# A change to a kernel

A Trainium2 kernel in raw Bass. Each change is traced through the code before it is run; then its result is given, and at the end why.

## The inputs

From the reference program:

~~~python
D_MODEL = 1024
BATCH = 1
SEQ = 256
DEPTH = 2
GRID_W = 64
Q_BLOCK = 128
EPS = 1e-6
MIN_FORGET = 1e-20
A_HEADS = 6
A_KV_HEADS = 2
A_GROUP = A_HEADS // A_KV_HEADS
A_HEAD_DIM = 64
A_AXIS_DIM = A_HEAD_DIM // 2
ROPE_THETA = 10000.0
A_WIDTH = A_HEADS * A_HEAD_DIM
A_KV_WIDTH = A_KV_HEADS * A_HEAD_DIM
B_HEADS = 4
B_HEAD_DIM = 48
B_V_DIM = 2 * B_HEAD_DIM
B_QK_WIDTH = B_HEADS * 2 * B_HEAD_DIM
B_WIDTH = B_HEADS * B_V_DIM
C_HEADS = 4
C_KEY_DIM = 64
C_VAL_DIM = 64
C_KEY_WIDTH = C_HEADS * C_KEY_DIM
C_VAL_WIDTH = C_HEADS * C_VAL_DIM
C_CHUNK = 16
D_MIX = A_WIDTH + B_WIDTH + C_VAL_WIDTH
IN_SPLITS = (A_WIDTH, A_KV_WIDTH, A_KV_WIDTH,
             B_QK_WIDTH, B_QK_WIDTH, B_WIDTH,
             C_KEY_WIDTH, C_KEY_WIDTH, C_KEY_WIDTH, C_VAL_WIDTH, C_VAL_WIDTH)
IN_COLS = A_WIDTH + 2 * A_KV_WIDTH + 2 * B_QK_WIDTH + B_WIDTH + 3 * C_KEY_WIDTH + 2 * C_VAL_WIDTH
D_FF = 2816
CONV_W = 3
HEAD_DIM = 64
D_MIX_2 = D_MODEL
D_FF_2 = 2752
NEG_INF = -1e30
def setup_inputs(seed=0):
    out = dict(first_inputs(seed))
    for name, value in second_inputs(seed + 1).items():
        if name != "x":
            out[name + "_2"] = value
    return out
def setup_inputs(seed=0):
    import zlib
    import numpy as np
    out = dict(_drawn_inputs(seed))
    spreads = {}
    factors = {'a_q_norm': 8.0,
     'a_k_norm': 8.0,
     'b_q_norm': 4.32,
     'b_k_norm': 4.499,
     'b_sub_norm': 4.035,
     'c_lb_logits': 3.246,
     'c_out_norm': 6.294,
     'conv_b': 3.641,
     'ev_conv_b_2': 4.69,
     'ev_ln_g_2': 3.803,
     'ev_ln_b_2': 22.419,
     'ev_q_norm_g_2': 8.0,
     'ev_k_norm_g_2': 8.0,
     'ev_sinks_2': 200.0,
     'od_q_norm_g_2': 8.0,
     'od_k_norm_g_2': 8.0,
     'od_pool_scale_2': 9.214}
    for name, (base, spread) in spreads.items():
        noise = np.random.default_rng([zlib.crc32(name.encode()), seed]).standard_normal(out[name].shape)
        drawn = base * np.exp(spread * noise) if base else spread * noise
        out[name] = __import__('jax').numpy.asarray(drawn.astype(out[name].dtype))
    for name, factor in factors.items():
        out[name] = (out[name] * factor).astype(out[name].dtype)
    return out
~~~

## The kernel

This version passes the check below. Parts that the changes do not touch are left out, as marked.

~~~python
import math
import numpy as np
P = 128
D = 1024
SEQ = 256
DC = D // P
FC = 22
KD = FC // 2
RING = 4
EPS = 1e-6
LOWEST = -3.0e38
PHASES = [("mix1", 0), ("ffn1", 0), ("mix1", 1), ("ffn1", 1), ("ffn2", 0), ("even", 0),
          ("ffn2", 1), ("ffn2", 2), ("odd", 0), ("ffn2", 3)]
IN_UNITS = {"mix1": 26, "even": 14, "odd": 16}
UNITS = {"mix1": 26 + 8, "even": 14 + 8, "odd": 16 + 8, "ffn1": 2 * FC + 16, "ffn2": 2 * FC - 1 + 16}
# ... lines 16 to 29 left out
ROW_LAM, ROW_SUB, ROW_CON, ROW_SINK, NROW = 0, 384, 384 + 768, 384 + 768 + 512, 384 + 768 + 512 + 8
# ... lines 31 to 70 left out
def build_program(nc, xin, wa, wb, prm_d, row_d, const_d, bias_d, mask_d, pw_d, out):
# ... lines 72 to 77 left out
    NPH = len(PHASES)
    U0 = [sum(UNITS[k] for k, _ in PHASES[:n]) for n in range(NPH + 1)]
    NU = U0[-1]
    is_mix = [k in IN_UNITS for k, _ in PHASES]
# ... lines 82 to 89 left out
    with ctx:
        def sb(name, shape, dt=f32, c=ctx):
            return c.enter_context(nc.sbuf_tensor(name, shape, dt))
        def sem(name):
            return ctx.enter_context(nc.semaphore(name))
        raw = sb("raw", [P, RING, KD * P])
        wh = sb("wh", [P, RING, KD * P], r32)
        wl = sb("wl", [P, RING, KD * P], r32)
        x = sb("x", [P, DC * SEQ])
        hx = sb("hx", [P, 2, DC * SEQ], r32)
        hh, hl = hx[:, 0, :], hx[:, 1, :]
        mx = sb("mx", [P, 2, DC * SEQ], r32)
        mh, ml = mx[:, 0, :], mx[:, 1, :]
# ... lines 103 to 108 left out
        sq = sb("sq", [P, 2 * SEQ])
        acc = sb("acc", [P, SEQ])
# ... lines 111 to 132 left out
        gb = [ctx.enter_context(nc.psum_tensor(f"gb{n}", [P, 512], f32)) for n in range(4)]
        mb = [ctx.enter_context(nc.psum_tensor(f"mb{n}", [P, 512], f32)) for n in range(4)]
        atf = at[:, :, :, :].rearrange("p a b c -> p (a b c)")
# ... lines 136 to 149 left out
        def mc(buf, c, n=1):
            return buf[:, c * SEQ:(c + n) * SEQ]
# ... lines 152 to 166 left out
        s_sqx = sem("x_chunk_squared")
        s_hi, s_lo, s_pe = sem("w_hi_ready"), sem("w_lo_ready"), sem("unit_multiplied")
# ... lines 169 to 171 left out
        s_acc, s_ss, s_lg = sem("squares_summed"), sem("x_sum_ready"), sem("x_log_ready")
# ... lines 173 to 176 left out
        s_ko = sem("out_chunk_multiplied")
        s_eps, s_ini, s_inie = sem("eps_set"), sem("start_values"), sem("start_exps")
        NAMES = ("qk_squared qk_sums qk_log qk_rsd qk_normed v_transposed v_tokens scores maxima exps "
                 "probs probs_turned probsT attn_out mix_hi mix_lo").split()
        OWN = {"mix1": ("rotated roped attn_copied mix_psum mix_sbuf gate_sigs gates_ready k_packed level_scores diag_copied level_copied totals q_up k_up stats "
                        "stats_log stats_rsd c_copied").split(),
               "even": "sigmoids diagonals operands taps_multiplied convolved ln_operand ln_sum ln_log ln_rsd ln_out ln_sig".split(), "odd": ["mix_psum", "pooled"]}
        M = {n: {w: sem(f"{k}{l}_{w}") for w in NAMES + OWN[k]}
             for n, (k, l) in enumerate(PHASES) if k in IN_UNITS}
        def norm_gain(n):
            kind, l = PHASES[n]
            return {"mix1": ("n1", 8 * l), "ffn1": ("nf", 8 * l), "even": ("n2", 8), "odd": ("n2", 32),
                    "ffn2": ("n2", 8 * (0, 2, 3, 5)[l % 4])}[kind]
        def qk_groups(kind, l):
            if kind == "mix1":
# ... lines 192 to 196 left out
        V_GROUPS = {"mix1": [(M1_AV, 1, 0), (M1_CG, 2, 768), (M1_CV, 2, 512), (M1_BV, 2, 128), (M1_BV + 2, 1, 384)],
                    "even": [(8, 1, 0)], "odd": [(0, 2, 0), (2, 2, 256)]}
        def heads(kind):
            if kind == "mix1":
# ... lines 201 to 203 left out
                              -(2.0 ** (-2.0 * (h + 1))) * 48 ** 0.5, 128 + 96 * h, 96, None, 0, h=h) for h in range(4)])
            if kind == "even":
                return [Head([(10 + c, 9, 64 * g)], 64, 1.0, 64 * g, 64, 4 + c, 64 * g, sink=c + 4 * g)
                        for c in range(4) for g in range(2)]
            return [Head([(4 + 2 * (h // 2), 5 + 2 * (h // 2), 64 * (h % 2))], 64, 1.0, 64 * h, 64, h // 2, 64 * (h % 2), cnt=True)
# ... lines 209 to 214 stand in the diff
        W = {"mix1": [(1, "sqr", 0), (2, "sum", 0), (2, "norm", 0), (3, "sqr", 1), (4, "sum", 1), (4, "norm", 1),
                      (5, "rotate", 0), (5, "rope", 0), (6, "turn", 0), (7, "rotate", 1), (7, "rope", 1),
                      (9, "attn", 0), (10, "attn", 1), (11, "attn", 2), (12, "attn", 3), (13, "attn", 4), (13, "gates", 0),
                      (14, "attn", 5), (16, "level", 0), (17, "turn", 1), (17, "level", 1), (18, "turn", 2),
                      (18, "level", 2), (19, "level", 3), (19, "turn", 3), (20, "level", 4), (20, "turn", 4), (20, "sqr", 2),
# ... lines 220 to 228 stand in the diff
                      (7, "conv", 9), (8, "taps", 3), (8, "conv", 10), (8, "diag", 4), (9, "turn", 0), (9, "convolved", 0),
                      (9, "conv", 11), (9, "diag", 5), (10, "diag", 6), (11, "sqr", 0), (11, "diag", 7), (12, "sum", 0),
                      (12, "norm", 0), (12, "sqr", 1), (12, "taps", 4), (13, "attn", 0), (13, "sum", 1), (13, "norm", 1),
                      (13, "sqr", 2), (13, "taps", 5), (14, "attn", 1), (14, "sum", 2), (14, "norm", 2), (14, "attn", 2),
                      (14, "taps", 6), (14, "attn", 3), (14, "taps", 7), (14, "attn", 4), (14, "convolved", 1),
                      (14, "attn", 5), (14, "ln", 0), (14, "ln", 1), (14, "attn", 6), (14, "ln", 2), (14, "attn", 7),
                      (14, "attn", 8), (14, "kout", 0), (14, "ln", 3), (14, "attn", 9), (14, "ln", 4),
                      (14, "kout", 1), (14, "attn", 10), (14, "ln", 5), (14, "ksplit", 0), (14, "attn", 11), (14, "ksplit", 1)],
             "odd": [(2, "turn", 0), (4, "turn", 1), (5, "sqr", 0), (6, "sum", 0), (6, "norm", 0), (7, "sqr", 1), (8, "sum", 1),
                     (8, "norm", 1), (8, "attn", 0), (9, "sqr", 2), (9, "attn", 1), (10, "sum", 2), (10, "norm", 2),
                     (10, "attn", 2), (11, "sqr", 3), (11, "attn", 3), (12, "sum", 3), (12, "norm", 3), (12, "attn", 4),
                     (13, "attn", 5), (14, "attn", 6), (14, "pool", 0), (15, "attn", 7), (15, "pool", 1), (16, "attn", 8),
                     (16, "kout", 0), (16, "pool", 2), (16, "attn", 9), (16, "kout", 1), (16, "pool", 3), (16, "ksplit", 0),
                     (16, "attn", 10), (16, "kout", 2), (16, "ksplit", 1), (16, "attn", 11), (16, "ksplit", 2)]}
        def outputs(kind, what, t):
            if what == "attn":
# ... lines 245 to 248 left out
            return {"post": 3, "pool": 1}.get(what, 0)
# ... lines 250 to 257 left out
        def sums_of(o):
            return gb[o % 4][:, o // 4 * SEQ:(o // 4 + 1) * SEQ]
        INIT_STEP = 8
        def bank_of(kind, u):
            if kind == "even":
                return u % 3
            return u % 4 if kind != "mix1" or u < 13 else u % 2
        def taps_of(part):
            return range(8 * part, min(31, 8 * part + 8))
        def freed_by(kind, u):
            return max([v + 1 for v in range(u) if bank_of(kind, v) == bank_of(kind, u)] + [0])
# ... lines 269 to 274 left out
        def placed(kind, what):
            return sum(w == what for _, w, _ in W[kind])
        K0 = [(DC - 1) * sum(is_mix[:n]) for n in range(NPH)]
# ... lines 278 to 281 left out
        def _(sp):
# ... lines 283 to 294 left out
            def load(i, slot, src, width):
                if not isinstance(i, int) or i >= RING:
                    sp.wait_ge(s_lo, i - (RING - 1))
                sp.dma_start(raw[:, slot, 0:width], src).then_inc(s_raw[slot], 16)
            for n, (kind, l) in enumerate(PHASES):
                if is_mix[n]:
# ... lines 301 to 303 left out
                    for u in range(UNITS[kind]):
                        i = U0[n] + u
# ... lines 306 to 308 left out
                else:
                    with sp.Fori(0, UP[kind] // 4) as it:
                        for j in range(4):
                            i = U0[n] + j
                            load(it * 4 + i, i % RING, AP(wa.tensor, it * (4 * P * DC * P) + (na + j) * (P * DC * P),
                                                          [[DC * P, P], [1, DC * P]]), DC * P)
                    for u in range(UP[kind] // 4 * 4, UP[kind]):
                        load(U0[n] + u, (U0[n] + u) % RING, wa[na + u, :, :], DC * P)
                    na += UP[kind]
                    with sp.Fori(0, 4) as it:
                        for j in range(4):
                            i = U0[n] + UP[kind] + j
# ... lines 321 to 323 left out
            for c in range(DC):
                sp.wait_ge(s_xo, DC * (NPH - 1) + c + 1)
# ... lines 326 to 328 left out
        def _(pool):
            steps = [0]
            def link(ins):
                steps[0] += 1
                ins.then_inc(s_pch, 1)
                pool.wait_ge(s_pch, steps[0])
            nc.gpsimd.memset(gs[:, :, :], 0.0).then_inc(s_eps, 1)
            nc.gpsimd.memset(eps[:, :], EPS).then_inc(s_eps, 1)
            def norm(n):
                for c in range(DC):
                    pool.wait_ge(s_xo, DC * (n - 1) + c + 1)
                    xc = x[:, c * SEQ:(c + 1) * SEQ]
# ... lines 341 to 348 stand in the diff
                            ins.then_inc(s_acc, 1)
            def square(m, n, g, group):
                c, gains, _ = group
                w = len(gains) * SEQ
                pool.wait_ge(s_y, Y0[n] + c + len(gains))
                if g >= 1:
                    pool.wait_ge(m["qk_normed"], g)
                nc.gpsimd.tensor_tensor(sq[:, 0:w], yc(c, len(gains)), yc(c, len(gains)), ALU.mult).then_inc(m["qk_squared"], 1)
            def key_level(m, b):
# ... lines 358 to 366 left out
                for hp in range(2):
                    kv = view(kk[:, hp, 0, 0:1], [[2 * w, nblk // 2], [SEQ + w, 2], [1, w]])
                    tot = view(src[:, 3 * hp + 1, 1:2], [[2, nblk // 2], [step - 1, 2], [0, w]])
                    ins = nc.gpsimd.tensor_tensor(kv, kv, tot, ALU.mult)
                ins.then_inc(m["k_up"], 1)
# ... lines 372 to 379 left out
            def pool_chunk(m, c, n):
# ... lines 381 to 385 left out
                link(nc.gpsimd.tensor_copy(qqf[:, 8:8 + SEQ], yc(12 + c)))
                for k in range(c + 1):
                    a, b = bufs[k % 2], bufs[(k + 1) % 2]
                    link(nc.gpsimd.tensor_tensor(b[:, 8:8 + SEQ], a[:, 8:8 + SEQ], a[:, 8 - 2 ** k:8 - 2 ** k + SEQ], ALU.add))
                p, sums = atf[:, c * SEQ:(c + 1) * SEQ], bufs[(c + 1) % 2]
                nc.gpsimd.tensor_tensor(p[:, 0:16], sums[:, 8:24], con[:, C_INV + 16 * c:C_INV + 16 * (c + 1)], ALU.mult)
                inv = con[:, C_INV + 16 * c + 15:C_INV + 16 * c + 16]
                link(nc.gpsimd.tensor_tensor(p[:, 16:SEQ], sums[:, 24:8 + SEQ], view(inv, [[0, SEQ - 16]]), ALU.mult))
                nc.gpsimd.tensor_tensor(p, p, yc(12 + c), ALU.subtract).then_inc(m["pooled"], 1)
            for n, (kind, l) in enumerate(PHASES):
                if n:
                    norm(n)
                if is_mix[n]:
                    for _, what, g in W[kind]:
                        if what == "sqr":
                            square(M[n], n, g, qk_groups(kind, l)[g])
# ... lines 402 to 420 left out
        def _(act):
            def split(i, slot, nt, loaded):
                act.wait_ge(s_raw[slot], loaded)
                if not isinstance(i, int) or i >= RING:
                    act.wait_ge(s_pe, i - (RING - 1))
                nc.scalar.activation(wh[:, slot, 0:nt * P], raw[:, slot, 0:nt * P], ACT.Copy).then_inc(s_hi, 1)
            def split_next(i):
                if i < NU:
                    split(i, i % RING, k_tiles(i), 16 * (i // RING + 1))
            def gain_hi(n, c):
                if n < NPH:
                    if n:
                        act.wait_ge(s_xo, c + (DC * (n - 1) + 1))
                    gain, g0 = norm_gain(n)
                    g = PRM[gain] + g0
                    if isinstance(c, int):
                        part, at0 = slice(c * SEQ, (c + 1) * SEQ), slice(g + c, g + c + 1)
# ... lines 438 to 447 stand in the diff
                nc.scalar.activation(rstd[:, :], rstd[:, :], ACT.Exp, scale=-0.5).then_inc(s_rs, 1)
            def softmax_exp(m, hs, t):
                h = hs[t]
                for k in range(len(h.rows)):
                    r = row0(hs, t) + k
# ... lines 453 to 455 left out
                    for qt in range(2):
# ... lines 457 to 460 left out
                        ins = nc.scalar.activation(pr[:, r % 6, cs], src, ACT.Exp, bias=small[:, o:o + 1], scale=h.d ** -0.5,
                                                   accum_out=acc_out)
                    if h.sink is not None:
                        for qt in range(2):
                            o = 2 * (r % 4) + qt
                            ins = nc.scalar.activation(small[:, 24 + o:25 + o], row[:, ROW_SINK + h.sink:ROW_SINK + h.sink + 1],
                                                       ACT.Exp, bias=small[:, o:o + 1])
                    ins.then_inc(m["exps"], 1)
            def pack_keys(m, v):
# ... lines 470 to 476 left out
                for hp in range(2):
                    ins = nc.scalar.activation(kc[v % 2][:, hp, :].rearrange("p (a b c) -> p a b c", b=2, c=w),
                                               view(kk[:, hp, 0, 0:1], [[2 * w, SEQ // (2 * w)], [SEQ + w, 2], [1, w]]),
                                               ACT.Copy)
                ins.then_inc(m["k_packed"], 1)
# ... lines 482 to 502 left out
            def do(what, g, m, n, kind, l):
                if what == "sum":
# ... lines 505 to 507 left out
                    nc.scalar.activation(sq[:, 0:w], MISC[:, 0:w], ACT.Ln, bias=eps[:, 0:1], scale=1.0 / d).then_inc(m["qk_log"], 1)
                    act.wait_ge(m["qk_log"], g + 1)
                    nc.scalar.activation(sq[:, 0:w], sq[:, 0:w], ACT.Exp, scale=-0.5).then_inc(m["qk_rsd"], 1)
# ... lines 511 to 516 left out
                elif what == "gates":
                    act.wait_ge(s_y, Y0[n] + M1_CG + 2)
                    nc.scalar.activation(atf[:, 0:8 * SEQ], yc(M1_CQ, 8), ACT.Sigmoid).then_inc(m["gate_sigs"], 1)
                    roots()
                elif what == "level":
                    if g == 0:
                        pack_keys(m, 1)
                        act.wait_ge(m["level_scores"], 1)
                        for b in range(2):
                            nc.scalar.activation(square_blocks(b), level_bank(gb[2 + b]), ACT.Copy).then_inc(m["diag_copied"], 1)
                    elif g < NL:
                        pack_keys(m, g + 1)
                    elif g == NL + 1:
                        act.wait_ge(m["level_scores"], NL + 2)
                        for b in range(2):
                            nc.scalar.activation(cross_blocks(b), level_bank(gb[2 + b]), ACT.Copy).then_inc(m["diag_copied"], 1)
                elif what == "cout":
                    act.wait_ge(m["mix_psum"], 1)
                    nc.scalar.activation(tmo[:, :, 384:640], pair(gb[2][:, :]), ACT.Copy).then_inc(m["c_copied"], 1)
                elif what == "post":
# ... lines 537 to 540 left out
                    for k, (c, w) in enumerate([(3, 2), (5, 2), (7, 1)]):
                        act.wait_ge(m["mix_psum"], k + 2)
                        nc.scalar.activation(mc(mh, c, w), mb[(0, 1, 3)[k]][:, 0:w * SEQ], ACT.Copy).then_inc(m["mix_hi"], 1)
                elif what == "sig":
                    act.wait_ge(s_y, Y0[n] + 2 * g + 2)
                    nc.scalar.activation(yc(2 * g + 1), yc(2 * g + 1), ACT.Sigmoid).then_inc(m["sigmoids"], 1)
                    if g == 3:
                        roots()
# ... lines 549 to 554 left out
                elif what == "convolved":
                    c = 2 * g + 1
                    act.wait_ge(m["taps_multiplied"], 4 * g + 4)
                    nc.scalar.activation(yc(2 * c), gb[3][:, 0:SEQ], ACT.Identity, bias=col("ecb", c)).then_inc(m["convolved"], 1)
# ... lines 559 to 563 left out
                elif what == "ln" and g == 4:
# ... lines 565 to 567 left out
                    for c in range(4):
                        act.wait_ge(m["ln_sig"], c + 1)
                        nc.scalar.activation(mc(mh, c), yc(2 * c + 1), ACT.Copy).then_inc(m["mix_hi"], 1)
                elif what == "ksplit":
                    split_next(U0[n] + IN_UNITS[kind] + g + RING)
                elif what == "pool":
                    act.wait_ge(m["mix_psum"], g + 1)
                    nc.scalar.activation(mc(mh, 4 + g), MISC[:, 0:SEQ], ACT.Copy, scale=col("ps", g)).then_inc(m["mix_hi"], 1)
            def mixer(n, kind, l):
                m, nin = M[n], IN_UNITS[kind]
                for u in range(nin + 1):
                    if u < nin:
                        split_next(U0[n] + u + RING)
                    if n == 0 and u == INIT_STEP:
                        act.wait_ge(s_ini, 1)
                        nc.scalar.activation(par[:, 8:16], par[:, 0:8], ACT.Exp).then_inc(s_inie, 1)
                    for what, g in plan(kind, u):
                        do(what, g, m, n, kind, l)
                for r in range(placed(kind, "ksplit"), LATE):
# ... lines 587 to 594 stand in the diff
                    p, i = it * 2 + (F + j), it * 4 + (U + 2 * j)
                    def ahead(k):
                        if last:
                            split_next(i + k + RING)
                        else:
                            b = U + 2 * j + k + RING
# ... lines 601 to 603 left out
                    if both:
                        act.wait_ge(s_pe, i + 1)
                        nc.scalar.activation(low[0:HALF, j, 0, :], gb[2 * j][0:HALF, SEQ:2 * SEQ], ACT.Copy).then_inc(s_gl, 1)
                        nc.scalar.activation(low[HALF:P, j, 1, :], gb[2 * j][HALF:P, SEQ:2 * SEQ], ACT.Copy).then_inc(s_vl, 1)
# ... lines 608 to 613 left out
                    if not conv:
                        act.wait_ge(s_pe, i + 1)
                        nc.scalar.activation(low[:, j, 0, :], gb[2 * j][:, SEQ:2 * SEQ], ACT.Copy).then_inc(s_gl, 1)
# ... lines 617 to 629 left out
                    act.wait_ge(s_pe, i + 2)
                    nc.scalar.activation(low[:, j, 1, :], gb[2 * j + 1][:, SEQ:2 * SEQ], ACT.Copy).then_inc(s_vl, 1)
# ... lines 632 to 669 left out
            for c in range(DC):
                nc.scalar.activation(mc(atf, c), mc(x, c), ACT.Square).then_inc(s_sqx, 1)
# ... lines 672 to 680 left out
        def _(dve):
            steps = [0]
            def link(ins):
                steps[0] += 1
                ins.then_inc(s_dch, 1)
                dve.wait_ge(s_dch, steps[0])
            def link_second(ins):
                steps[0] += 1
                ins.then_inc(s_dch, 1)
                dve.wait_ge(s_dch, steps[0] - 1)
            def split(i, slot, nt):
                dve.wait_ge(s_hi, i + 1)
                nc.vector.tensor_tensor(wl[:, slot, 0:nt * P], raw[:, slot, 0:nt * P], wh[:, slot, 0:nt * P].bitcast(f32),
                                        ALU.subtract).then_inc(s_lo, 1)
            def split_next(i):
                if i < NU:
                    split(i, i % RING, k_tiles(i))
            def gain_lo(n, c):
                if n < NPH:
# ... lines 700 to 706 left out
                    nc.vector.scalar_tensor_tensor(out=hl[:, part], in0=x[:, part], scalar=prm[:, at0],
                                                   in1=hh[:, part].bitcast(f32), op0=ALU.mult, op1=ALU.subtract).then_inc(s_hl, 1)
# ... lines 709 to 739 left out
            def norm(n):
                dve.wait_ge(s_rs, n + 1)
            def head_norm(m, g, kind, l):
                c, gains, _ = qk_groups(kind, l)[g]
                dve.wait_ge(m["qk_rsd"], g + 1)
                for k, (name, at0) in enumerate(gains):
                    gain = col(name, at0) if name != "bq" else bqs[:, 4 * l + (c - M1_B) // 2:4 * l + (c - M1_B) // 2 + 1]
                    ins = nc.vector.scalar_tensor_tensor(out=yc(c + k), in0=yc(c + k), scalar=gain,
                                                         in1=sq[:, k * SEQ:(k + 1) * SEQ], op0=ALU.mult, op1=ALU.mult)
                ins.then_inc(m["qk_normed"], 1)
            def rope(m, g):
# ... lines 751 to 756 left out
                nc.vector.tensor_tensor(yv, yv, tmp, ALU.add).then_inc(m["roped"], 1)
# ... lines 758 to 775 left out
            def convolve(m, c, part):
# ... lines 777 to 790 left out
                if part == 3:
                    nc.vector.tensor_tensor(val, val, gate, ALU.add).then_inc(m["ln_operand"], 1)
# ... lines 793 to 797 left out
            def layer_norm(m, g):
# ... lines 799 to 811 left out
                elif g == 5:
                    done = before("even", "ln", 4)
                    for c in range(4):
                        dve.wait_ge(m["mix_hi"], done + c + 1)
                        nc.vector.tensor_tensor(mc(ml, c), yc(2 * c + 1), mc(mh, c).bitcast(f32), ALU.subtract).then_inc(m["mix_lo"], 1)
# ... lines 817 to 869 left out
            def level(m, v):
# ... lines 871 to 875 left out
                for k in range(2):
                    nc.vector.copy_predicated(square_blocks(k), view(msk[:, b, 0:1], [[0, 2], [0, 2], [1, P]]),
                                              level_bank(gb[2 + k])).then_inc(m["level_copied"], 1)
                if b >= 1:
                    dve.wait_ge(m["totals"], b)
                for hp in range(2):
                    qv = view(qq[:, hp, 0, 0:1], [[2 * w, nblk // 2], [SEQ + w, 2], [1, w]])
                    tot = view(src[:, 3 * hp, 1:2], [[2, nblk // 2], [src.shape[-1] - 1, 2], [0, w]])
                    ins = nc.vector.tensor_tensor(qv, qv, tot, ALU.mult)
                ins.then_inc(m["q_up"], 1)
            def attention(m, kind, hs, t, l):
# ... lines 887 to 890 left out
                if outputs(kind, "attn", t):
                    j = (t - 4) // 2
                    c = hs[t - 4].chunk
                    dve.wait_ge(m["mix_hi"], before(kind, "attn", t) + 1)
                    nc.vector.tensor_tensor(mc(ml, c), mb[3][:, (j % 2) * SEQ:(j % 2 + 1) * SEQ],
                                            mc(mh, c).bitcast(f32), ALU.subtract).then_inc(m["mix_lo"], 1)
            def out_norms(m, l):
# ... lines 898 to 923 left out
                for g, (c, w) in enumerate([(3, 2), (5, 2), (7, 1)]):
                    dve.wait_ge(m["mix_hi"], done + g + 1)
                    nc.vector.tensor_tensor(mc(ml, c, w), mb[(0, 1, 3)[g]][:, 0:w * SEQ],
                                            mc(mh, c, w).bitcast(f32), ALU.subtract).then_inc(m["mix_lo"], 1)
            def do(what, g, m, n, kind, l):
                if what == "norm":
# ... lines 930 to 938 left out
                elif what == "attn":
# ... lines 940 to 942 left out
                elif what == "post":
# ... lines 944 to 946 left out
                elif what == "ksplit":
                    split_next(U0[n] + IN_UNITS[kind] + g + RING)
                elif what == "pool":
                    dve.wait_ge(m["mix_hi"], before(kind, "pool", g) + 1)
                    nc.vector.scalar_tensor_tensor(out=mc(ml, 4 + g), in0=MISC[:, 0:SEQ], scalar=col("ps", g),
                                                   in1=mc(mh, 4 + g).bitcast(f32), op0=ALU.mult, op1=ALU.subtract).then_inc(m["mix_lo"], 1)
            def mixer(n, kind, l):
                m, nin = M[n], IN_UNITS[kind]
                dve.wait_ge(s_tab, T0[n])
                for u in range(nin + 1):
                    if u < nin:
                        dve.wait_ge(s_pe, U0[n] + u + 1)
                        nc.vector.tensor_tensor(yc(u), gb[bank_of(kind, u)][:, 0:SEQ], rstd[:, :], ALU.mult).then_inc(s_y, 1)
                        split_next(U0[n] + u + RING)
# ... lines 961 to 964 left out
                for r in range(placed(kind, "ksplit"), LATE):
                    split_next(U0[n] + nin + r + RING)
                for o in range(DC + 1):
                    if o < DC - 1:
                        dve.wait_ge(s_ko, K0[n] + o + 1)
                    elif o == DC - 1:
                        dve.wait_ge(s_pe, U0[n + 1])
                    if o < DC:
                        xc = x[:, o * SEQ:(o + 1) * SEQ]
# ... lines 974 to 981 stand in the diff
                    p, i = it * 2 + (F + j), it * 4 + (U + 2 * j)
                    val, t = gb[2 * j + 1], tap[:, j, :]
                    def ahead(k):
                        if last:
                            split_next(i + k + RING)
# ... lines 987 to 989 left out
                    if both:
                        gate, t = gs[0:HALF, j, 1:SEQ + 1], tap[0:HALF, j, :]
                        dve.wait_ge(s_gl, it * 2 + (B0[n] + j + 1))
                        nc.vector.tensor_tensor(gate, gb[2 * j][0:HALF, 0:SEQ], low[0:HALF, j, 0, :], ALU.add).then_inc(s_gadd, 1)
# ... lines 994 to 998 left out
                        nc.vector.tensor_tensor(gu[0:HALF, j, :], gb[2 * j][HALF:P, 0:SEQ], low[HALF:P, j, 1, :],
                                                ALU.add).then_inc(s_vadd, 1)
# ... lines 1001 to 1005 left out
                    if not conv:
                        dve.wait_ge(s_gl, it * 2 + (B0[n] + j + 1))
                        nc.vector.tensor_tensor(gate, gb[2 * j][:, 0:SEQ], low[:, j, 0, :], ALU.add).then_inc(s_gadd, 1)
# ... lines 1009 to 1011 left out
                    else:
                        dve.wait_ge(s_pe, i + 1)
                        nc.vector.tensor_tensor(gate, gb[2 * j][:, 0:SEQ], rstd[:, :], ALU.mult).then_inc(s_gs, 1)
# ... lines 1015 to 1017 left out
                        nc.vector.scalar_tensor_tensor(out=t, in0=gs[:, j, 0:SEQ], scalar=w0, in1=t,
                                                       op0=ALU.mult, op1=ALU.add).then_inc(s_c1, 1)
                        dve.wait_ge(s_c1, it * 2 + (C + j + 1))
                        nc.vector.scalar_tensor_tensor(out=t, in0=gs[:, j, 2:SEQ + 2], scalar=w2, in1=t,
                                                       op0=ALU.mult, op1=ALU.add).then_inc(s_conv, 1)
# ... lines 1023 to 1026 left out
                    nc.vector.tensor_tensor(gu[:, j, :], val[:, 0:SEQ], low[:, j, 1, :], ALU.add).then_inc(s_vadd, 1)
# ... lines 1028 to 1031 left out
                def down(it, j, last):
# ... lines 1033 to 1039 left out
                    dve.wait_ge(s_pe, it * 4 + (b + 2))
                    xc = x[:, ds(it * (2 * SEQ) + j * SEQ, SEQ)]
                    nc.vector.scalar_tensor_tensor(out=xc, in0=gb[j][:, 0:SEQ], scalar=1.0 if conv else 0.5, in1=xc,
                                                   op0=ALU.mult, op1=ALU.add).then_inc(s_xa, 1)
                    dve.wait_ge(s_xa, it * 2 + (X0[n] + j + 1))
                    nc.vector.scalar_tensor_tensor(out=xc, in0=gb[j][:, SEQ:2 * SEQ], scalar=1.0 if conv else 0.5, in1=xc,
                                                   op0=ALU.mult, op1=ALU.add).then_inc(s_xo, 1)
# ... lines 1047 to 1072 left out
            for n, (kind, l) in enumerate(PHASES):
                norm(n)
                if is_mix[n]:
# ... lines 1076 to 1079 left out
        def _(pe):
            def tiles(i, slot, bank, nt, rhs_h, rhs_l, start, stop, ready=None):
                pe.wait_ge(s_lo, i + 1)
                for k in range(nt):
                    if ready is not None:
                        ready(k)
                    a, b = wh[:, slot, k * P:(k + 1) * P], wl[:, slot, k * P:(k + 1) * P]
                    nc.tensor.matmul(bank, a, rhs_h(k), start=start and k == 0, stop=False)
                    nc.tensor.matmul(bank, a, rhs_l(k), start=False, stop=False)
                    last = nc.tensor.matmul(bank, b, rhs_h(k), start=False, stop=stop and k == nt - 1)
                last.then_inc(s_pe, 1)
            def joined(i, slot, bank, nt, both, high, start, stop, ready=None):
                pe.wait_ge(s_lo, i + 1)
                for k in range(nt):
                    if ready is not None:
                        ready(k)
                    a, b = wh[:, slot, k * P:(k + 1) * P], wl[:, slot, k * P:(k + 1) * P]
                    if k < nt - 1:
                        nc.tensor.matmul(bank[:, :], a, both(k), start=start and k == 0, stop=False)
                        nc.tensor.matmul(bank[:, 0:SEQ], b, high(k), start=False, stop=False)
                    else:
                        nc.tensor.matmul(bank[:, 0:SEQ], b, high(k), start=False, stop=False)
                        last = nc.tensor.matmul(bank[:, :], a, both(k), start=False, stop=stop)
                last.then_inc(s_pe, 1)
            def norm(n):
                if n == 0:
                    pe.wait_ge(s_one, 16)
                    for c in range(DC):
                        pe.wait_ge(s_sqx, c + 1)
                        last = nc.tensor.matmul(MISC[:, 0:SEQ], ones, mc(atf, c), start=c == 0, stop=c == DC - 1)
                    last.then_inc(s_ss, 1)
                    return
                pe.wait_ge(s_acc, n)
                nc.tensor.matmul(MISC[:, 0:SEQ], ones, acc[:, :], start=True, stop=True).then_inc(s_ss, 1)
            def both_h(k):
                return view(mc(hh, k), [[DC * SEQ, 2], [1, SEQ]])
            def first_unit(n):
                i = U0[n]
                if n:
                    pe.wait_ge(s_xo, DC * n - 1)
                def ready(k):
                    pe.wait_ge(s_hl, DC * n + k + 1)
                if PHASES[n][0] == "ffn2":
# ... lines 1123 to 1129 stand in the diff
                    pe.wait_ge(*reader[0])
                reader[0] = (sem, value)
            def level(m, v, n):
                if v == 0:
                    pe.wait_ge(m["gates_ready"], 1)
                    pe.wait_ge(s_y, Y0[n] + 13)
# ... lines 1136 to 1145 left out
                for i in range(2):
                    for h in range(4):
                        hp, b0 = h // 2, 64 * (h % 2)
                        part = slice(b0, b0 + 64)
                        o = gb[2 + h % 2][:, (2 * hp + i) * P:(2 * hp + i + 1) * P]
# ... lines 1151 to 1164 left out
            def scores(m, kind, l, hs, t):
                need = max(group_of(kind, l, c) for qc, kc_, _ in hs[t].rows for c in (qc, kc_))
                pe.wait_ge(m["qk_normed"], need + 1)
                if kind == "mix1":
# ... lines 1169 to 1188 left out
            def attend(m, kind, hs, t):
                h = hs[t]
                groups = V_GROUPS[kind]
                pe.wait_ge(m["v_tokens"], 1 if kind == "mix1" and h.chunk is not None else len(groups))
# ... lines 1193 to 1203 left out
                else:
                    j = t // 2
                    if j >= 1 and t % 2 == 0:
                        pe.wait_ge(m["mix_lo"], before(kind, "attn", 2 * j + 3) + 1)
# ... lines 1208 to 1211 left out
            def do(what, g, m, n, kind, l):
                if what == "sum":
# ... lines 1214 to 1216 left out
                    nc.tensor.matmul(MISC[:, 0:w], con[:, C_BLK:C_BLK + P], sq[:, 0:w], start=True, stop=True).then_inc(m["qk_sums"], 1)
# ... lines 1218 to 1242 left out
                elif what == "cout":
# ... lines 1244 to 1246 left out
                    for tile in range(2):
                        for h in range(4):
                            for s in range(2):
                                last = nc.tensor.matmul(gb[2][:, tile * SEQ + 64 * h:tile * SEQ + 64 * (h + 1)],
# ... lines 1251 to 1253 left out
                elif what == "post":
                    pe.wait_ge(m["mix_sbuf"], 1)
                    pe.wait_ge(s_y, Y0[n] + IN_UNITS[kind])
# ... lines 1257 to 1263 left out
                elif what == "taps":
# ... lines 1265 to 1269 left out
                    for k in taps_of(g % 4):
                        last = nc.tensor.matmul(gb[3][:, 0:SEQ], dg[:, k, :], operand[c][:, k:k + SEQ], start=k == 0, stop=k == 30)
# ... lines 1272 to 1284 left out
                    last.then_inc(m["ln_sum"], 1)
                elif what == "kout":
                    out_rows(m, n, kind, g)
                elif what == "pool":
                    pe.wait_ge(m["pooled"], g + 1)
                    take_misc(m["mix_lo"], before(kind, "pool", g) + 1)
# ... lines 1291 to 1305 stand in the diff
                    pe.wait_ge(s_y, Y0[n] + IN_UNITS[kind])
# ... lines 1307 to 1314 stand in the diff
                for u in range(nin + 1):
                    i = U0[n] + u
                    if u == 0:
                        first_unit(n)
# ... lines 1319 to 1325 stand in the diff
                    out_rows(m, n, kind, r)
                for r in range(LATE, DC):
                    operands_of(m, n, kind, r)
                for o in range(DC):
# ... lines 1330 to 1340 stand in the diff
                    for k in range(units):
                        i = it * 4 + (U + 2 * j + k)
                        if first and j + k == 0:
                            first_unit(n)
                            continue
                        if not first and k == 0:
                            pe.wait_ge(s_gu, it * 2 + (F + j - 1))
                        slot, bank = (U + 2 * j + k) % RING, gb[2 * j + k]
# ... lines 1349 to 1355 stand in the diff
                    for j in range(2):
                        up(it, j, False)
                for p in range(UP[kind] // 4 * 2, FC):
                    up(p // 2, p % 2, False, min(2, UP[kind] - 2 * p))
                def down(it, j, first):
                    for k in range(2):
                        b = U + UP[kind] + 2 * j + k
                        if not first and k == 0:
                            pe.wait_ge(s_xo, it * 2 + (DC * n + j - 1))
                        joined(it * 4 + b, b % RING, gb[j], KD,
                               lambda c: view(mc(guh, k * KD + c), [[FC * SEQ, 2], [1, SEQ]]),
                               lambda c: mc(guh, k * KD + c), k == 0, k == 1,
                               (lambda c: pe.wait_ge(s_gul, F + k * KD + c + 1)) if first and j == 0 else None)
# ... lines 1369 to 1374 left out
            for n, (kind, l) in enumerate(PHASES):
                if is_mix[n]:
# ... lines 1377 to 1379 left out
def units_of(w):
    k, n = w.shape
    return w.reshape(k // P, P, n // P, P).transpose(2, 1, 0, 3).reshape(n // P, P, k)
def up_units(gate, val):
    whole = gate.shape[1] // P * P
    g, v = units_of(gate[:, :whole]), units_of(val[:, :whole])
    units = np.stack([g, v], 1).reshape(2 * g.shape[0], P, -1)
    if whole < gate.shape[1]:
        units = np.concatenate([units, units_of(np.concatenate([gate[:, whole:], val[:, whole:]], 1))], 0)
    return units
def down_units(w):
# ... lines 1391 to 1397 stand in the diff
    return np.concatenate([a, np.zeros(shape, a.dtype)], axis)
def per_chunk(v):
    return v.reshape(-1, P).T
def kernel(**inputs):
    import concourse.bacc as _bacc
    from concourse import mybir as _mybir
    from concourse.bass_utils import run_bass_kernel_spmd as _run
    a = {k: np.asarray(v) for k, v in inputs.items()}
    ff = FC * P
    def m1_columns(w):
        c = np.split(w, np.cumsum([384, 128, 128, 384, 384, 384, 256, 256, 256, 256]), axis=1)
        aq, ak, av, bq, bk, bv, cq, cf, cb, cv, cg = c
        aq = aq.reshape(D, 2, 3, 64).transpose(0, 2, 1, 3).reshape(D, 384)
        bq, bk = (pad_to(t.reshape(D, 8, 48), 64, 2).reshape(D, 512) for t in (bq, bk))
        bqk = np.stack([bq.reshape(D, 4, P), bk.reshape(D, 4, P)], 2).reshape(D, 1024)
        return np.concatenate([aq, ak, av, cq, cf, cb, cg, cv, bv, bqk], 1)
    def m1_rows(w):
        return np.concatenate([w[:384].reshape(2, 3, 64, D).transpose(1, 0, 2, 3).reshape(384, D), w[384:]], 0)
    def ev_columns(w):
        val, gate, q, k, v = np.split(w, np.cumsum([512, 512, 512, 128]), axis=1)
        q = q.reshape(D, 2, 4, 64).transpose(0, 2, 1, 3).reshape(D, 512)
        vg = np.stack([val.reshape(D, 4, P), gate.reshape(D, 4, P)], 2).reshape(D, 1024)
        return np.concatenate([vg, v, k, q], 1)
    def od_columns(w):
        q, k, v, u = np.split(w, 4, axis=1)
        qk = np.stack([q.reshape(D, 4, P), k.reshape(D, 4, P)], 2).reshape(D, 1024)
        return np.concatenate([v, qk, u], 1)
    def ev_rows(w):
        return np.concatenate([w[:512], w[512:].reshape(2, 4, 64, D).transpose(1, 0, 2, 3).reshape(512, D)], 0)
    wa, wb = [], []
    for kind, l in PHASES:
        if kind == "mix1":
# ... lines 1430 to 1432 left out
        elif kind == "odd":
# ... lines 1434 to 1441 left out
    def both_heads(g):
        return np.concatenate([g, g])[:, None]
# ... lines 1444 to 1456 left out
    ins = {
# ... lines 1458 to 1461 left out
    ins = {f"in_{k}": np.ascontiguousarray(v) for k, v in ins.items()}
# ... lines 1463 to 1469 left out
~~~

## The check

Each version is built for the chip and then run in the instruction-level simulator with its race detector on. The run must end, and the outputs must be finite and agree with the reference within bounds. A version can fail by a data race, a semaphore race, a deadlock, NaN or inf, wrong values, a read of memory that it has not written, or a refusal by the build. The simulator fills memory that was never written with NaN and refuses most reads of bytes that still belong to an earlier tile.

## Change 1, to the kernel above

~~~diff
--- before.py
+++ after.py
@@ -209,6 +209,11 @@
                     for h in range(8)]
         OUT_CHUNKS = {"mix1": [0, 1, 2, 3, 4, 5, 6, 7], "even": [4, 5, 6, 0, 1, 2, 3, 7], "odd": [0, 4, 1, 5, 6, 2, 7, 3]}
         LATE = DC - 3
+        SUM_AT = 4
+        LATE_ROWS = DC - LATE
+        SPLIT_BEHIND = {3: LATE, 6: LATE + 1, 7: LATE + 2}
+        ACT_SQUARES = (1, 3, 5, 7)
+        SQ0 = [DC + len(ACT_SQUARES) * sum(is_mix[:n - 1]) if n else 0 for n in range(NPH)]
         def row0(hs, t):
             return sum(len(h.rows) for h in hs[:t])
         NL = len(LEVELS)
@@ -220,9 +225,7 @@
                       (21, "level", 5), (21, "sum", 2), (21, "norm", 2), (22, "level", 6), (22, "sqr", 3), (23, "level", 7),
                       (23, "sum", 3), (23, "attn", 6), (23, "norm", 3), (24, "level", 8), (24, "sqr", 4), (25, "sum", 4),
                       (25, "norm", 4), (25, "attn", 7), (25, "sqr", 5), (26, "cout", 0), (26, "sum", 5), (26, "norm", 5)] +
-                     [(26, "attn", t) for t in range(8, 12)] +
-                     [(26, "kout", 0), (26, "attn", 12), (26, "attn", 13), (26, "ksplit", 0), (26, "kout", 1), (26, "kout", 2),
-                      (26, "post", 0)],
+                     [(26, "attn", t) for t in range(8, 14)] + [(26, "kout", 0), (26, "kout", 1), (26, "kout", 2), (26, "post", 0)],
              "even": [(1, "sig", 0), (1, "diag", 0), (2, "conv", 0), (2, "diag", 1), (3, "sig", 1), (3, "operand", 0),
                       (3, "conv", 1), (3, "diag", 2), (4, "conv", 2), (4, "diag", 3), (5, "sig", 2), (5, "taps", 0),
                       (5, "conv", 3), (6, "taps", 1), (6, "conv", 8), (7, "sig", 3), (7, "taps", 2), (7, "operand", 1),
@@ -341,8 +344,13 @@
                     if c == 0:
                         link(nc.gpsimd.tensor_tensor(acc[:, :], xc, xc, ALU.mult))
                     else:
-                        link(nc.gpsimd.tensor_tensor(sq[:, 0:SEQ], xc, xc, ALU.mult))
-                        ins = nc.gpsimd.tensor_tensor(acc[:, :], acc[:, :], sq[:, 0:SEQ], ALU.add)
+                        square = sq[:, 0:SEQ]
+                        if is_mix[n - 1] and c in ACT_SQUARES:
+                            pool.wait_ge(s_sqx, SQ0[n] + ACT_SQUARES.index(c) + 1)
+                            square = mc(atf, c)
+                        else:
+                            link(nc.gpsimd.tensor_tensor(square, xc, xc, ALU.mult))
+                        ins = nc.gpsimd.tensor_tensor(acc[:, :], acc[:, :], square, ALU.add)
                         if c < DC - 1:
                             link(ins)
                         else:
@@ -438,10 +446,14 @@
                     else:
                         part, at0 = ds(c * SEQ, SEQ), ds(c + g, 1)
                     nc.scalar.activation(hh[:, part], x[:, part], ACT.Copy, scale=prm[:, at0]).then_inc(s_hh, 1)
+            def square_x(n, c):
+                if n < NPH and c in ACT_SQUARES:
+                    nc.scalar.activation(mc(atf, c), x[:, c * SEQ:(c + 1) * SEQ], ACT.Square).then_inc(s_sqx, 1)
             def roots():
                 nc.scalar.preload_act_table_set("natural_log_exp_and_others")
             def norm(n):
-                roots()
+                if n == 0 or PHASES[n - 1][0] not in ("mix1", "odd"):
+                    roots()
                 act.wait_ge(s_ss, n + 1)
                 nc.scalar.activation(rstd[:, :], MISC[:, 0:SEQ], ACT.Ln, bias=eps[:, 0:1], scale=1.0 / D).then_inc(s_lg, 1)
                 act.wait_ge(s_lg, n + 1)
@@ -587,8 +599,9 @@
                     split_next(U0[n] + nin + r + RING)
                 for o in range(DC):
                     gain_hi(n + 1, o)
-                for r in range(LATE, DC):
-                    split_next(U0[n] + nin + r + RING)
+                    square_x(n + 1, o)
+                    if o in SPLIT_BEHIND:
+                        split_next(U0[n] + nin + SPLIT_BEHIND[o] + RING)
             def feed_forward(n, kind, l):
                 F, C, U, conv = F0[n], G0[n], U0[n], kind == "ffn1"
                 def up(it, j, last, both=False):
@@ -974,8 +987,8 @@
                         nc.vector.tensor_tensor(xc, sums_of(o), xc, ALU.add).then_inc(s_xo, 1)
                     if o >= 1:
                         gain_lo(n + 1, o - 1)
-                for r in range(LATE, DC):
-                    split_next(U0[n] + nin + r + RING)
+                        if o - 1 in SPLIT_BEHIND:
+                            split_next(U0[n] + nin + SPLIT_BEHIND[o - 1] + RING)
             def feed_forward(n, kind, l):
                 F, C, U, conv = F0[n], G0[n], U0[n], kind == "ffn1"
                 def up(it, j, last, both=False):
@@ -1123,7 +1136,10 @@
                     joined(i, i % RING, gb[0], DC, both_h, lambda k: mc(hh, k), True, True, ready)
                 else:
                     tiles(i, i % RING, gb[0][:, 0:SEQ], DC, lambda k: mc(hh, k), lambda k: mc(hl, k), True, True, ready)
-                norm(n)
+                if n == 0:
+                    norm(n)
+            def sum_within(n):
+                return lambda k: norm(n) if k == SUM_AT else None
             reader = [None]
             def take_misc(sem, value):
                 if reader[0] is not None:
@@ -1291,15 +1307,22 @@
                     nc.tensor.matmul(MISC[:, 0:SEQ], poolw[:, g, :], atf[:, g * SEQ:(g + 1) * SEQ], start=True,
                                      stop=True).then_inc(m["mix_psum"], 1)
             def operands_of(m, n, kind, r):
-                pe.wait_ge(s_lo, U0[n] + IN_UNITS[kind] + r + 1)
                 pe.wait_ge(m["mix_lo"], (4, 4, 5, 5, 6)[r - 3] if kind == "mix1" and r >= 3 else r + 1)
             def out_block(n, kind, r, o):
-                c, slot = OUT_CHUNKS[kind][r], (U0[n] + IN_UNITS[kind] + r) % RING
-                a, b = wh[:, slot, o * P:(o + 1) * P], wl[:, slot, o * P:(o + 1) * P]
+                k = (o * LATE_ROWS + r - LATE) % DC if r >= LATE else o
+                unit = LATE + (o * LATE_ROWS + r - LATE) // DC if r >= LATE else r
+                c, slot = OUT_CHUNKS[kind][r], (U0[n] + IN_UNITS[kind] + unit) % RING
+                if k == 0:
+                    pe.wait_ge(s_lo, U0[n] + IN_UNITS[kind] + unit + 1)
+                a, b = wh[:, slot, k * P:(k + 1) * P], wl[:, slot, k * P:(k + 1) * P]
                 bank = sums_of(o)
                 nc.tensor.matmul(bank, a, mc(mh, c), start=r == 0 and o < 4, stop=False, skip_group_check=True)
                 nc.tensor.matmul(bank, a, mc(ml, c), start=False, stop=False, skip_group_check=True)
-                return nc.tensor.matmul(bank, b, mc(mh, c), start=False, stop=r == DC - 1, skip_group_check=True)
+                last = nc.tensor.matmul(bank, b, mc(mh, c), start=False, stop=r == DC - 1, skip_group_check=True)
+                if k == DC - 1:
+                    last.then_inc(s_pe, 1)
+                elif r == DC - 1:
+                    last.then_inc(s_ko, 1)
             def out_rows(m, n, kind, r):
                 operands_of(m, n, kind, r)
                 if r == 0:
@@ -1307,8 +1330,7 @@
                     if kind == "mix1":
                         pe.wait_ge(m["c_copied"], 1)
                 for o in range(DC):
-                    last = out_block(n, kind, r, o)
-                last.then_inc(s_pe, 1)
+                    out_block(n, kind, r, o)
             def mixer(n, kind, l):
                 m, nin = M[n], IN_UNITS[kind]
                 reader[0] = (s_lg, n + 1)
@@ -1319,7 +1341,8 @@
                     elif u < nin:
                         if freed_by(kind, u):
                             pe.wait_ge(s_y, Y0[n] + freed_by(kind, u))
-                        tiles(i, i % RING, gb[bank_of(kind, u)][:, 0:SEQ], DC, lambda k: mc(hh, k), lambda k: mc(hl, k), True, True)
+                        tiles(i, i % RING, gb[bank_of(kind, u)][:, 0:SEQ], DC, lambda k: mc(hh, k), lambda k: mc(hl, k), True, True,
+                              sum_within(n) if n and u == 1 else None)
                     for what, g in plan(kind, u):
                         do(what, g, m, n, kind, l)
                 for r in range(placed(kind, "kout"), LATE):
@@ -1330,11 +1353,7 @@
                     if o >= 4:
                         pe.wait_ge(s_xo, DC * n + o - 3)
                     for r in range(LATE, DC):
-                        last = out_block(n, kind, r, o)
-                        if o == DC - 1:
-                            last.then_inc(s_pe, 1)
-                        elif r == DC - 1:
-                            last.then_inc(s_ko, 1)
+                        out_block(n, kind, r, o)
             def feed_forward(n, kind, l):
                 F, U = F0[n], U0[n]
                 def up(it, j, first, units=2):
@@ -1349,7 +1368,8 @@
                         if kind == "ffn1" and k == 0:
                             tiles(i, slot, bank[:, 0:SEQ], DC, lambda c: mc(hh, c), lambda c: mc(hl, c), True, True)
                         else:
-                            joined(i, slot, bank, DC, both_h, lambda c: mc(hh, c), True, True)
+                            joined(i, slot, bank, DC, both_h, lambda c: mc(hh, c), True, True,
+                                   sum_within(n) if first and j == 0 else None)
                 for j in range(2):
                     up(0, j, True)
                 with pe.Fori(1, UP[kind] // 4) as it:
@@ -1391,7 +1411,9 @@
     u = units_of(w)
     return u.reshape(DC, P, 2, KD * P).transpose(0, 2, 1, 3).reshape(2 * DC, P, KD * P)
 def row_units(w, order):
-    return w.reshape(DC, P, D)[order]
+    r = w.reshape(DC, P, DC, P)[order]
+    late = r[DC - 3:].transpose(2, 0, 1, 3).reshape(3, DC, P, P).transpose(0, 2, 1, 3)
+    return np.concatenate([r[:DC - 3], late], 0).reshape(DC, P, D)
 def pad_to(a, n, axis):
     shape = list(a.shape)
     shape[axis] = n - shape[axis]
~~~

### Trace

1. Hunks in order.
 - Constants: SUM_AT=4, LATE_ROWS=3, SPLIT_BEHIND={3:5, 6:6, 7:7}, ACT_SQUARES=(1,3,5,7), SQ0.
 - mix1 schedule: attn 12 and 13 move ahead of kout 0, and its ksplit entry goes.
 - Pool `norm`: odd chunks after a mixer come from `atf`, gated by s_sqx.
 - ACT: `square_x` is new, `roots()` becomes conditional, and late splits move into the chunk loop.
 - DVE: the same late splits move.
 - PE: `norm(n)` moves from `first_unit` into unit 1 at k=4. `operands_of` loses its s_lo wait, and `out_block` remaps the late weights and does the s_pe/s_ko increments itself.
 - Host: `row_units` reorders the last three rows.

2. Weight layout. `r[5:]` is [3,P,8,P]; transpose(2,0,1,3) gives [o, row, P, P]. The reshape to (3,8,P,P) numbers the blocks 3o+(r-5), cut into unit and k. The last transpose gives [unit,P,k,P]. The kernel uses `k = (o * LATE_ROWS + r - LATE) % DC` and unit LATE + that // 8. At o=0,r=5 the index is 0, unit 5 k 0; at o=2,r=6 it is 7, unit 5 k 7; at o=7,r=7 it is 23, unit 7 k 7. Rows 0 to 4 keep k=o. Host and kernel agree.

3. Could a late unit be read before its split? The removed s_lo wait is replaced by `if k == 0: pe.wait_ge(s_lo, ...unit + 1)`. Early rows meet k=0 at o=0. Unit 5 starts at index 0, unit 6 at index 8 (o=2,r=7), unit 7 at index 16 (o=5,r=6). Each wait precedes the first read of that slot, and PE takes its queue in order.

4. Counts of s_pe and s_ko. k=7 occurs at index 7, 15 (o=5,r=5) and 23 (o=7,r=7): three s_pe, plus five from rows 0 to 4, so 8 = the output units of UNITS. s_ko needs r=7 with k other than 7. Index 3o+2 is 2,5,8,11,14,17,20 for o=0..6, none being 7 mod 8, so 7 increments, matching `K0`. For o=7 the increment is s_pe, and DVE waits `s_pe, U0[n + 1]` there.

5. Split versus PE reuse of slots. Splits r=0..4 reach unit nin+8, next phase's unit 0, whose s_pe wait is met by row 4. Behind o=3, ACT splits nin+9, waiting for s_pe U0+nin+6, unit 5 complete; that is raised at o=2, with no chunk wait before it. Behind o=6, nin+10 needs unit 6, raised at o=5,r=5; PE at o=5 waits only for `s_xo` of chunk 1. Behind o=7, nin+11 needs unit 7, the end of the block. The order stays rising, so `s_hi` and `s_lo` still name the right units, and the WAR on wh/wl stays behind s_pe.

6. Circular wait? DVE iteration 4 adds chunk 4, does gain_lo(3), then waits s_hi for nin+9. ACT reaches that split after gain_hi(3) and a square of chunk 3, needing four s_xo, already given. DVE iteration 7 adds chunk 7 after s_pe reaches U0[n+1], for which PE at o=7 needs chunk 3 only. It then does gain_lo(6) and waits nin+10. Iteration 8 waits nin+11, behind ACT's gain_hi(7), fed by chunk 7. SP loads need s_lo of four units earlier: nin+11 needs nin+7, split long before. No cycle appears.

7. mix1 schedule. With no ksplit, `placed` is 0 and both engines split r=0..4 after the plan. kout 0,1,2 use units nin..nin+2, already split by u=nin-1 (up to nin+3). Row 3 uses nin+3, row 4 uses nin+4. `post` runs on PE before row 3 and consumes no unit, so ACT and DVE can finish the plan. attn 12 and 13 formerly ran beside live sums in gb, so running them earlier needs nothing from kout.

8. Moved norm matmul. It waits s_acc n inside unit 1. Mixers use bank 1; FFN uses gb[1] (k=1 goes through `joined` also for ffn1). MISC's definition is left out, but it cannot be a gb bank: the pool work writes it while kout sums occupy gb[0..3]. Its start=True therefore clears another bank's bits, not the open group. It runs once per phase: `first and j == 0` with k=0 taken by `first_unit`. n=0 keeps the old call.

9. Which waits did the old position supply to unit 1? It ensured all chunk adds before gb[1] was rewritten. Now `first_unit` waits `s_hl, DC * n + 8`; gain_lo of chunk 7 follows s_hh, which follows ACT's s_xo wait for chunk 7. The PSUM reads of gb[1] are finished. MISC's earlier readers are covered by s_acc, behind every s_xo. No printed W entry lies at u=0, so none takes MISC ahead of norm.

10. Deadlock over s_ss? ACT and DVE wait at phase start for rstd, while PE needs unit 1's weights. Those were split in the preceding phase: a mixer starts at u+RING, and step 5 shows units 0..3 ready after a mixer. s_acc needs Pool, which needs s_xo and s_sqx, both given before ACT and DVE enter the next norm.

11. s_sqx values. Start gives 8. After mixer 0, n=1: SQ0=8, waits 9..12. n=3: is_mix[:2] sums to 1, SQ0=12. n=6: is_mix[:5] gives 2, SQ0=16. n=9: is_mix[:8] gives 3, SQ0=20. ACT gives four per mixer in order 1,3,5,7. ACT is the only printed incrementer.

12. `atf` bytes. ACT writes chunk c after s_xo of chunk c, itself after the s_ko of the late rows, hence after every earlier PE read of attention weights or pooled data; MATMULs complete in program order, as the Trainium skill's TensorE page states. Pool reads them after s_sqx. The next mixer is two phases on, behind s_acc. The allocation of `at` is left out; its eight chunks were already written by the start squares. Whether an FFN buffer overlays it is not printed.

13. Pool arithmetic: `square` is local to `norm`, so the function `square` is untouched. At c=1 acc is linked from c=0; at c=2 the sq write follows a linked add; at c=7 the final add raises s_acc. Operands are SBUF, legal for Pool.

14. Table sets. Could Ln or Exp run with the wrong set? mix1 calls roots() after its Sigmoid, and odd prints only Ln, Exp, Copy and Square work; even still reloads. The Trainium skill's ScalarE page puts exp and ln in one set, with cheap fillers in every set, and says a compiler pass normally places a load before an activation that needs one. Square already ran before the first roots(). Values should hold.

15. Weighing: the riskiest new access is Pool's read of ACT's squares in `atf`, closed by `pool.wait_ge(s_sqx, SQ0[n] + ACT_SQUARES.index(c) + 1)`; next is the remapped late unit, closed by the k==0 wait. The leftover doubt is an unseen overlay of `at`. The forecast is a pass.

Verdict before the run: it passes the check (chance of passing: 88 in 100).

### Result

The version passed the check. It also gave the right result on a Trainium2 chip.

## Why change 1 passed

A near version failed with a data race:

~~~text
PsumBankConflict: PSUM bank conflict (core 0): Activation READ(mb2) and the earlier PE WRITE(mb2) both use PSUM bank 6, partitions 0-31, and nothing orders them: the earlier instruction is PE instruction #4601 and engine Activation is only synchronized with PE instructions through #4584.
Prior Instruction I-10959 :  PE Matmult wait:S[squares_summed]>=4 out=[dt.float32@mb2_set:[[512, 128], [1, 256]]] in=[dt.float32@acc_set:[[256, 128], [1, 256]], dt.float32@con_set+256:[[1088, 128], [1, 128]]] start_tensor_calc=True stop_tensor_calc=True tile_size=(128, 128) tile_position=(0, 0)  update:S[x_sum_ready]++1
[cut]
~~~

From that version to this one:

~~~diff
--- before.py
+++ after.py
@@ -1370,5 +1370,5 @@
                         else:
                             joined(i, slot, bank, DC, both_h, lambda c: mc(hh, c), True, True,
-                                   sum_within(n) if first and j + k == 1 else None)
+                                   sum_within(n) if first and j == 0 else None)
                 for j in range(2):
                     up(0, j, True)
~~~

The easiest thing to break was the sum matmul moved into the second unit of a feed-forward phase. It must run once per phase. The line that keeps this is `sum_within(n) if first and j == 0 else None`: with `j == 0`, k=0 goes to `first_unit` and `continue`, so only k=1 passes the hook.

The near version had `first and j + k == 1`. That is true at j=0, k=1 and again at j=1, k=0. In `ffn1` the second case takes the `tiles` branch, which has no hook. In `ffn2` it takes `joined`, so `norm(n)` runs twice.

The message names a PE Matmult waiting `S[squares_summed]>=4`, which is `norm(4)`, the first `ffn2` phase, writing mb2. Likely it is the second copy: after the first sum, four k-steps of the second unit and four of the third give 16 matmuls, so the repeat is the 17th, and 4601 - 4584 = 17. The Activation read is likely the `ACT.Ln` on `MISC[:, 0:SEQ]`; its `s_ss` wait covers only the first copy. The rule against unordered engines on one bank and quadrant stands in both the message and the Trainium skill's PSUM page. The repeat also raises `s_ss` once too often; the effect of that is not run.

The trace in hindsight. The forecast was right. Step 8 decided it: "It runs once per phase: `first and j == 0` with k=0 taken by `first_unit`" is exactly what the near version lacked, though step 15 ranked other risks first.

One false detail: step 12, "The next mixer is two phases on", holds for `PHASES` index 0 to 2 only; from 2 to 5 and from 5 to 8 it is three, which leaves more room. The slot, index and semaphore counts in steps 2 to 6 and 11 recount correctly.

Step 8 inferred, with MISC's definition left out, that it cannot be a gb bank; the message shows mb2. Step 12 left an overlay of `at` open, and step 14 leaned on compiler placement of table loads; the simulator and chip runs gave right results with both.

To carry over. When a once-per-phase instruction moves into a loop body as a hook, list every (j, k) trip that satisfies its condition and every branch that carries the hook, for each kind of phase. A repeat can rewrite a PSUM bank that another engine is still reading on the first increment.
